# A change to a kernel

A Trainium2 kernel in Tile. Each change is traced through the code before it is run; then its result is given, and at the end why.

## The inputs

From the reference program:

~~~python
D_MODEL = 2048
BATCH = 1
SEQ = 256
DEPTH = 2
DEC_BATCH = 1
DEC_SEQ = 64
PAST_LEN = 256
CHUNK = 64
N_EVEN = (DEPTH + 1) // 2
N_ODD = DEPTH // 2
EPS = 1e-6
SSM_HEAD_DIM = 64
SSM_INNER = D_MODEL
SSM_HEADS = SSM_INNER // SSM_HEAD_DIM
SSM_GROUPS = 4
SSM_STATE = 128
SSM_CONV = 4
SSM_CONV_DIM = SSM_INNER + 2 * SSM_GROUPS * SSM_STATE
ATT_HEAD_DIM = 64
ATT_INNER = D_MODEL
ATT_HEADS = ATT_INNER // ATT_HEAD_DIM
ATT_KV_HEADS = 8
ATT_GROUP = ATT_HEADS // ATT_KV_HEADS
KV_DIM = ATT_KV_HEADS * ATT_HEAD_DIM
WINDOW = 128
CONV_WIDTH = 2 * D_MODEL
SHORT_CONV = 3
EVEN_PROJ = 2 * SSM_INNER + 2 * SSM_GROUPS * SSM_STATE + SSM_HEADS + 2 * ATT_INNER + 2 * KV_DIM
EVEN_MIX = SSM_INNER + ATT_INNER
kernel_name = "hybrid_ssd_swa_shortconv_stream_step"
_drawn_inputs = setup_inputs
def setup_inputs(seed: int = 0) -> dict:
    key = jax.random.key(seed)
    ks = jax.random.split(key, 32)
    def nrm(k, shape, s=1.0):
        return s * jax.random.normal(k, shape, jnp.float32)
    D = D_MODEL
    dt0 = jnp.exp(jax.random.uniform(ks[13], (N_EVEN, SSM_HEADS), jnp.float32, math.log(1e-3), math.log(1e-1)))
    return {
        'x_prompt': nrm(ks[0], (BATCH, SEQ, D)),
        'x_sample': nrm(ks[1], (DEC_BATCH, DEC_SEQ, D)),
        'c_prompt': nrm(ks[2], (BATCH, D)),
        'c_sample': nrm(ks[3], (DEC_BATCH, D)),
        'cache_k': nrm(ks[4], (N_EVEN, DEC_BATCH, WINDOW, ATT_KV_HEADS, ATT_HEAD_DIM)),
        'cache_v': nrm(ks[5], (N_EVEN, DEC_BATCH, WINDOW, ATT_KV_HEADS, ATT_HEAD_DIM)),
        'state_conv_a': nrm(ks[6], (N_EVEN, DEC_BATCH, SSM_CONV - 1, SSM_CONV_DIM)),
        'state_ssm': nrm(ks[7], (N_EVEN, DEC_BATCH, SSM_HEADS, SSM_HEAD_DIM, SSM_STATE), 0.1),
        'state_conv_c': nrm(ks[8], (N_ODD, DEC_BATCH, SHORT_CONV - 1, CONV_WIDTH)),
        'w_ada': nrm(ks[9], (DEPTH, D, 3 * D), D ** -0.5),
        'b_ada': nrm(ks[10], (DEPTH, 3 * D), 0.01),
        'norm_pre': 1.0 + nrm(ks[11], (DEPTH, D), 0.1),
        'norm_post': 1.0 + nrm(ks[12], (DEPTH, D), 0.1),
        'w_in_even': nrm(ks[14], (N_EVEN, D, EVEN_PROJ), D ** -0.5),
        'conv_a_w': nrm(ks[15], (N_EVEN, SSM_CONV, SSM_CONV_DIM), SSM_CONV ** -0.5),
        'conv_a_b': nrm(ks[16], (N_EVEN, SSM_CONV_DIM), 0.1),
        'dt_bias': dt0 + jnp.log(-jnp.expm1(-dt0)),
        'a_log': jnp.log(jax.random.uniform(ks[17], (N_EVEN, SSM_HEADS), jnp.float32, 1.0, 16.0)),
        'd_skip': 1.0 + nrm(ks[18], (N_EVEN, SSM_HEADS), 0.1),
        'norm_ssm': 1.0 + nrm(ks[19], (N_EVEN, SSM_INNER), 0.1),
        'sinks': nrm(ks[20], (N_EVEN, ATT_HEADS)),
        'w_out_even': nrm(ks[21], (N_EVEN, EVEN_MIX, D), EVEN_MIX ** -0.5),
        'w_in_odd': nrm(ks[22], (N_ODD, D, 4 * CONV_WIDTH), D ** -0.5),
        'conv_c_w': nrm(ks[23], (N_ODD, SHORT_CONV, CONV_WIDTH), SHORT_CONV ** -0.5),
        'w_out_odd': nrm(ks[24], (N_ODD, CONV_WIDTH, D), CONV_WIDTH ** -0.5),
    }
def setup_inputs(seed=0):
    import zlib
    import numpy as np
    out = dict(_drawn_inputs(seed))
    spreads = {}
    factors = {'sinks': 8.0}
    for name, (base, spread) in spreads.items():
        noise = np.random.default_rng([zlib.crc32(name.encode()), seed]).standard_normal(out[name].shape)
        drawn = base * np.exp(spread * noise) if base else spread * noise
        out[name] = __import__('jax').numpy.asarray(drawn.astype(out[name].dtype))
    for name, factor in factors.items():
        out[name] = (out[name] * factor).astype(out[name].dtype)
    return out
~~~

## The kernel

This version passes the check below. Parts that the changes do not touch are left out, as marked.

~~~python
from contextlib import ExitStack
import concourse.bass as bass
import concourse.tile as tile
from concourse import mybir
from concourse.masks import make_identity
from concourse._compat import with_exitstack
F32 = mybir.dt.float32
F32R = mybir.dt.float32r
I32 = mybir.dt.int32
AF = mybir.ActivationFunctionType
ALU = mybir.AluOpType
AX = mybir.AxisListType
PSUM = bass.MemoryType.PSUM
D = 2048
KT = D // 128
TP, TS = 256, 64
T = TP + TS
NH = 32
NEG = -1.0e30
EPS = 1e-6
LOOK = 2
SPE = 18
AHEAD = 3
RATE_0, RATE_A, RATE_B, RATE_C, RATE_D = 0.24, 0.55, 0.2, 0.6, 0.14
SEGS = ((0, 0, TP), (1, TP, T))
@with_exitstack
def hybrid_stream_step(ctx: ExitStack, tc: tile.TileContext, i, o):
    nc = tc.nc
    V, S, G, PE = nc.vector, nc.scalar, nc.gpsimd, nc.tensor
    const = ctx.enter_context(tc.tile_pool(name="const", bufs=1))
    wp = ctx.enter_context(tc.tile_pool(name="wp", bufs=3))
    act = ctx.enter_context(tc.tile_pool(name="act", bufs=21))
    psm = ctx.enter_context(tc.tile_pool(name="psm", bufs=3, space=PSUM))
    pss = ctx.enter_context(tc.tile_pool(name="pss", bufs=4, space=PSUM))
    psa = ctx.enter_context(tc.tile_pool(name="psa", bufs=1, space=PSUM))
    dram = ctx.enter_context(tc.tile_pool(name="dram", bufs=1, space=bass.MemoryType.DRAM))
    wk = ctx.enter_context(tc.tile_pool(name="wk", bufs=2))
    ev = ExitStack()
    sp = [ev.enter_context(tc.tile_pool(name="spe", bufs=SPE)), 512]
    def gtile(name, dt=F32):
        return act.tile([128, 4, T], dt, tag="G", name=name)
    def stile(shape, name):
        t = sp[0].tile([128, sp[1]], F32, tag="S", name=name)
        n = 1
        for d in shape[1:]:
            n *= d
        t = t[:, 0:n]
        if len(shape) == 3:
            t = t.rearrange("p (a b) -> p a b", a=shape[1])
        return t[0 : shape[0]]
    def mmps(name):
        return psm.tile([128, T], F32, tag="mm", name=name)
    def sps(shape, name):
        return pss.tile(shape, F32, tag="sm", name=name)
    def load(name, ap, pool=None, eng=None):
        t = (pool or const).tile(list(ap.shape), F32, name=name)
        (eng or nc.sync).dma_start(t, ap)
        return t
    cT = load("cT", i["cT"])
    xin = [gtile(f"x{g}") for g in range(4)]
    for g in range(4):
        nc.sync.dma_start(xin[g], i["xT"][:, 4 * g : 4 * g + 4, :])
    w0 = [act.tile([128, 4, 256], F32, tag="G", name=f"w0_{n}") for n in range(8)]
    for n in range(4):
        nc.sync.dma_start(w0[n], i["wada0"][n])
    early = [wp.tile([128, 16, 128], F32, tag="w", name=f"early{n}") for n in range(2)]
# ... lines 67 to 74 left out
    ident = const.tile([128, 128], F32, name="ident")
    make_identity(nc, ident)
    ones = const.tile([128, 128], F32, name="ones")
    V.memset(ones, 1.0)
    tri = const.tile([128, 128], F32, name="tri")
    G.affine_select(tri, ones, pattern=[[1, 128]], base=0, channel_multiplier=-1, compare_op=ALU.is_ge, fill=0.0)
    cs = const.tile([128, KT, 32], F32, name="cs")
    V.memset(cs, 0.0)
    S.activation(cs[:, :, 0:2], cT, AF.Silu)
    es = const.tile([128, 2, 32], F32, name="es")
    V.memset(es, 0.0)
    for s in range(2):
        V.memset(es[:, s, s : s + 1], 1.0)
    jobs, tasks, wait = [], [], [0]
    side = {"gen": None, "rate": 0.0, "due": 0.0}
    def tick():
        if side["gen"]:
            side["due"] += side["rate"]
            while side["due"] >= 1.0:
                side["due"] -= 1.0
                if next(side["gen"], None) is None:
                    side["gen"] = None
                    break
        if tasks:
            wait[0] -= 1
            if wait[0] <= 0:
                step()
    def step():
        w = next(tasks[0], None)
        if w is None:
            tasks.pop(0)
            w = 1
        wait[0] = w
    def run():
        for _ in jobs.pop(0)():
            tick()
    def flush():
        while jobs:
            run()
    def finish_tasks():
        while tasks:
            step()
    def finish_side():
        while side["gen"] and next(side["gen"], None) is not None:
            pass
        side["gen"] = None
    def split(dst_h, dst_l, src):
        S.activation(dst_h, src, AF.Copy)
        V.tensor_tensor(dst_l, src, dst_h.bitcast(F32), op=ALU.subtract)
    def block(src, name, entries, h, pool=wp):
        if early:
            w = early.pop(0)
        else:
            w = pool.tile([128, 16 if pool is wp else 8, 128], F32, tag="w" if pool is wp else "G", name=name)
            nc.sync.dma_start(w[:, 0 : len(entries), :], src)
        for hf in range(len(entries) // 8):
            wh = wp.tile([128, 8, 128], F32R, tag="wh", name=f"{name}h{hf}")
            wl = wp.tile([128, 8, 128], F32R, tag="wl", name=f"{name}l{hf}")
            split(wh, wl, w[:, 8 * hf : 8 * hf + 8, :])
            def mm(wh=wh, wl=wl, part=entries[8 * hf : 8 * hf + 8]):
                for n, (get, kt, st, en, then) in enumerate(part):
                    ps = get()
                    xh, xl = h[0][kt // 4][:, kt % 4, :], h[1][kt // 4][:, kt % 4, :]
                    PE.matmul(ps, lhsT=wh[:, n, :], rhs=xh, start=st, stop=False)
                    PE.matmul(ps, lhsT=wh[:, n, :], rhs=xl, start=False, stop=False)
                    PE.matmul(ps, lhsT=wl[:, n, :], rhs=xh, start=False, stop=en)
                    if then:
                        then(ps)
                    if n % 4 == 3:
                        yield
            jobs.append(mm)
            while len(jobs) > LOOK:
                run()
    def once(name, make=mmps):
        got = []
        def get():
            if not got:
                got.append(make(name))
            return got[0]
        return get
    def unit(src, name, h, then):
        get = once("p" + name)
        block(src, "w" + name, [(get, k, k == 0, k == 15, then if k == 15 else None) for k in range(16)], h)
    def pair(src, name, h, k0, then):
        en = []
        for n in range(2):
            get = once(f"p{name}{n}")
            en += [(get, k0 + k, k == 0, k == 7, then[n] if k == 7 else None) for k in range(8)]
        block(src, "w" + name, en, h)
    mod = [const.tile([128, 3, KT, 2], F32, name=f"mod{l}") for l in range(2)]
    ada_ps = {}
    def ada_pe(l, b, sub, make=None, end=True, raw=None):
        if sub == 0:
            ada_ps[b] = make(f"adap{b}")[:, 0:128] if make else psa.tile([128, 128], F32, tag="ada", name=f"adap{l}_{b}")
        ps = ada_ps[b]
        w = raw
        if raw is None:
            w = wp.tile([128, 4, 512], F32, tag="w", name=f"adaw{l}_{b}_{sub}")
            nc.sync.dma_start(w, i["wada"][l, b, sub])
        for k in range(4):
            kt = 4 * sub + k
            for q in range(4):
                PE.matmul(ps[32 * q : 32 * q + 32, :], lhsT=cs[:, kt, :],
                          rhs=(w[k] if raw else w[:, k, :])[:, 128 * q : 128 * q + 128],
                          start=kt == 0, stop=kt == 15)
        if sub == 3 and end:
            ada_end(l, b, ps)
    def ada_side(blocks):
        kts = [(l, b, kt) for l, b in blocks for kt in range(16)]
        raw = {}
        def fetch(n):
            if n < len(kts):
                l, b, kt = kts[n]
                raw[n] = stile([128, 512], f"adas{l}_{b}_{kt}")
                nc.sync.dma_start(raw[n], i["wada"][l, b, kt // 4, :, kt % 4, :])
        for n in range(AHEAD):
            fetch(n)
        yield 1
        acc = None
        for n, (l, b, kt) in enumerate(kts):
            fetch(n + AHEAD)
            w = raw.pop(n)
            if kt == 0:
                acc = [stile([128, 512], f"adac{l}_{b}_{s}") for s in range(2)]
            for s in range(2):
                c = cs[:, kt, s : s + 1]
                if kt == 0:
                    V.tensor_scalar(acc[s], w, c, None, op0=ALU.mult)
                else:
                    V.scalar_tensor_tensor(acc[s], w, c, acc[s], op0=ALU.mult, op1=ALU.add)
            if kt == 15:
                ps = psa.tile([128, 128], F32, tag="ada", name=f"adap{l}_{b}")
                for s in range(2):
                    for q in range(4):
                        PE.matmul(ps[32 * q : 32 * q + 32, :], lhsT=es[:, s, :],
                                  rhs=acc[s][:, 128 * q : 128 * q + 128], start=s == 0, stop=s == 1)
                ada_end(l, b, ps)
            yield 1
    def ada_end(l, b, ps, one=None):
        row = wk.tile([128, 128], F32, tag="arow", name=f"adar{l}_{b}_{one}")
        nr = 128 if one is None else 64
        S.activation(row[0:nr], ps[0:nr], AF.Copy)
        pt = sps([128, 128], f"adat{l}_{b}_{one}")
        PE.transpose(pt[:, 0:nr], row[0:nr], ident[0:nr, 0:nr])
        got = pt.rearrange("p (q s) -> p q s", q=4)[:, :, 0:2]
        if one is not None:
            for m in range(2):
                V.tensor_scalar(mod[0][:, m, one, :], got[:, m, :], bada[:, 0, m, one : one + 1],
                                gpre[:, 0, one : one + 1] if m else 1.0, op0=ALU.add, op1=ALU.mult)
        elif b < 8:
            dst = mod[l][:, 0:2, 2 * b : 2 * b + 2, :]
            bia = bada[:, l, 0:2, 2 * b : 2 * b + 2]
            V.tensor_tensor(dst, got.rearrange("p (m t) s -> p m t s", m=2),
                            bia.unsqueeze(3).to_broadcast([128, 2, 2, 2]), op=ALU.add)
            V.tensor_tensor(dst[:, 1], dst[:, 1],
                            gpre[:, l, 2 * b : 2 * b + 2].unsqueeze(2).to_broadcast([128, 2, 2]),
                            op=ALU.mult)
        else:
            t0 = 4 * (b - 8)
            dst = mod[l][:, 2, t0 : t0 + 4, :]
            V.tensor_tensor(dst, got, bada[:, l, 2, t0 : t0 + 4].unsqueeze(2).to_broadcast([128, 4, 2]),
                            op=ALU.add)
            V.tensor_tensor(dst, dst, gpost[:, l, t0 : t0 + 4].unsqueeze(2).to_broadcast([128, 4, 2]),
                            op=ALU.mult)
    TB = ((0, 0, 128), (128, 0, 128), (192, 64, 64))
    def rstd(ps, n, name, table=False):
        v = wk.tile([128, 3], F32, tag="rv", name=name + "v")
        vh = wk.tile([128, 3], F32, tag="rh", name=name + "h")
        y = wk.tile([128, 3], F32, tag="ry", name=name + "y")
        t = wk.tile([128, 3], F32, tag="rt", name=name + "t")
        V.tensor_scalar(v, ps, 1.0 / n, EPS, op0=ALU.mult, op1=ALU.add)
        V.tensor_scalar(vh, ps, -0.5 / n, -0.5 * EPS, op0=ALU.mult, op1=ALU.add)
        if table:
            S.activation(t, v, AF.Sqrt)
            V.reciprocal(y, t)
        else:
            V.tensor_scalar(t.bitcast(I32), v.bitcast(I32), 1, None, op0=ALU.logical_shift_right)
            V.tensor_scalar(y.bitcast(I32), t.bitcast(I32), -1.0, float(0x5F3759DF), op0=ALU.mult, op1=ALU.add)
        for _ in range(1 if table else 3):
            V.tensor_tensor(t, y, y, op=ALU.mult)
            V.tensor_tensor(t, t, vh, op=ALU.mult)
            V.scalar_tensor_tensor(y, t, 1.5, y, op0=ALU.add, op1=ALU.mult)
        dg = wk.tile([128, 3, 128], F32, tag="dg", name=name + "d", bufs=1)
        pb = sps([128, T], name + "b")
        for b, (t0, c0, n_) in enumerate(TB):
            V.tensor_scalar(dg[:, b, :], ident, y[:, b : b + 1], None, op0=ALU.mult)
            PE.matmul(pb[:, t0 + c0 : t0 + c0 + n_], lhsT=ones, rhs=dg[:, b, c0 : c0 + n_], start=True, stop=True)
        return pb
    def by_token(acc, name, one):
        ps = sps([128, 3], name)
        for b, (t0, _, _) in enumerate(TB):
            PE.matmul(ps[:, b : b + 1], lhsT=acc[:, t0 : t0 + 128], rhs=one, start=True, stop=True)
        return ps
    def sumsq(acc, t, first, name):
        sq = stile([128, T], name)
        S.activation(sq, t, AF.Square)
        if first:
            V.tensor_copy(acc, sq)
        else:
            V.tensor_tensor(acc, acc, sq, op=ALU.add)
    def modulate(xt, rs, l, k0, nk, h):
        for kt in range(k0, k0 + nk):
            g, k = kt // 4, kt % 4
            if k == 0:
                h[0].append(gtile(f"hh{l}_{g}", F32R))
                h[1].append(gtile(f"hl{l}_{g}", F32R))
            t = stile([128, T], f"mt{l}_{kt}")
            for s, a, b in SEGS:
                sc, sh = mod[l][:, 1, kt, s : s + 1], mod[l][:, 0, kt, s : s + 1]
                hi = h[0][g][:, k, a:b]
                V.scalar_tensor_tensor(t[:, a:b], xt[g][:, k, a:b], sc, rs[:, a:b], op0=ALU.mult, op1=ALU.mult)
                S.activation(hi, t[:, a:b], AF.Identity, bias=sh)
                V.scalar_tensor_tensor(h[1][g][:, k, a:b], t[:, a:b], sh, hi.bitcast(F32),
                                       op0=ALU.add, op1=ALU.subtract)
    first = [(0, b, sub) for b in range(8) for sub in range(4)]
    sums = [stile([128, T], f"ss{n}") for n in range(2)]
    for k in range(KT):
        sumsq(sums[k % 2], xin[k // 4][:, k % 4, :], k < 2, f"ss0_{k}")
    acc0 = sums[0]
    V.tensor_tensor(acc0, acc0, sums[1], op=ALU.add)
    rsb = stile([128, T], "rsb")
    S.activation(rsb, rstd(by_token(acc0, "ss0t", ones[:, 0:1]), D, "r0"), AF.Copy)
    del first[0:4]
    del first[-4:]
    def ada_first(t):
        ps = psa.tile([128, 128], F32, tag="ada", name=f"adaf{t}")
        for kt in range(16):
            for q in range(2):
                PE.matmul(ps[32 * q : 32 * q + 32, :], lhsT=cs[:, kt, :],
                          rhs=w0[4 * t + kt // 4][:, kt % 4, 128 * q : 128 * q + 128], start=kt == 0, stop=kt == 15)
        ada_end(0, 0, ps, t)
    ada_first(0)
    ep = ev.enter_context(tc.tile_pool(name="ep", bufs=1))
    kT = [stile([128, 448], f"kT{p}") for p in range(4)]
    vt = [stile([128 if n < 3 else 64, 512], f"vt{n}") for n in range(4)]
    for p in range(4):
        G.dma_start(kT[p][:, 256:384], i["cachekT"][:, p, :])
    G.dma_start(vt[2], i["cachev"])
    sinks = load("sinks", i["sinksT"], ep, G)
    cw = load("cw", i["convaw"], ep, G)
    cb = load("cb", i["convab"], ep, G)
    dskip = load("dskip", i["dskipT"], ep, G)
    nssm = load("nssm", i["normssm"], ep, G)
    dtb = load("dtb", i["dtb"], ep, G)
    cprev = load("cprev", i["cprev"], ep, G)
    alog = ep.tile([128, NH], F32, name="alog")
    G.dma_start(alog, i["alog"].to_broadcast([128, NH]))
    nca = ep.tile([128, 24, 2, 3], F32, name="nca")
    h0 = ([], [])
    acc = [gtile(f"acc{g}") for g in range(2)]
    qps = {p: act.tile([128, 5, 4, 64], F32, tag="G", name=f"q{p}") for p in range(2)}
    gps = {p: gtile(f"g{p}") for p in range(2)}
    PIECES = ((0, 1), (1, 1), (2, 2), (4, 4), (8, 4), (12, 4))
    def start_unit(n, ps, j):
        g, u = n // 4, n % 4
        if g < 2:
            a = dst = acc[g][:, u, :]
        elif g % 2 == 0:
            a = dst = qps[g // 2 - 1][:, :, u, :]
            ps = ps.rearrange("p (c t) -> p c t", c=5)
        else:
            a = dst = gps[g // 2 - 1][:, u, :]
        if j == 0:
            S.activation(a, ps, AF.Copy)
            return
        end = j == len(PIECES) - 1
        if end and g == 0:
            for s0, s1, d0 in ((0, 256, 0), (256, 320, 384)):
                V.tensor_tensor(kT[u][:, d0 : d0 + s1 - s0], ps[:, s0:s1], a[:, s0:s1], op=ALU.add)
            G.dma_start(o["nk"][:, u, 0, :], kT[u][:, 128:256])
            G.dma_start(o["nk"][:, u, 1, :], kT[u][:, 320:448])
            return
        if end and g == 1:
            dst = stile([128, T], f"vT{u}")
        V.tensor_tensor(dst, ps, a, op=ALU.add)
        if end and g == 1:
            for m, t0, nt in ((0, 0, 128), (1, 128, 128), (3, 256, 64)):
                pt = sps([128, 128], f"vp{u}_{m}")
                PE.transpose(pt[0:nt, :], dst[:, t0 : t0 + nt], ident)
                S.activation(vt[m][:, 128 * u : 128 * u + 128], pt[0:nt, :], AF.Copy)
    modulate(xin, rsb, 0, 0, 1, h0)
    for j, (k0, nk) in enumerate(PIECES):
        nxt = PIECES[j + 1] if j + 1 < len(PIECES) else None
        left = [2 * nxt[1] if nxt and j else 0]
        aside = j == len(PIECES) - 2
        if aside:
            left[0] -= 4
        if j == 1:
            side["gen"], side["rate"] = ada_side([(0, 7)]), RATE_0
        total = left[0]
        def then(n, ps, j=j, left=left, total=total, nxt=nxt):
            start_unit(n, ps, j)
            if j == 0 and n == 8:
                ada_first(1)
                modulate(xin, rsb, 0, 1, 1, h0)
            while left[0] and (total - left[0]) < total * (n + 1) / 19:
                ada_pe(*first.pop(0))
                left[0] -= 1
                if not left[0] and not aside:
                    modulate(xin, rsb, 0, *nxt, h0)
            if aside and n == 17:
                finish_side()
                modulate(xin, rsb, 0, *nxt, h0)
        src = i["ws1"][k0] if nk == 1 else i["ws2"] if nk == 2 else i["ws4"][k0 // 4 - 1]
        nu = 8 if nk == 1 else 16 // nk
        for g in range(24 // nu):
            en = []
            for u in range(nu):
                n = nu * g + u
                get = once(f"s{j}_{n}")
                en += [(get, k0 + k, k == 0, k == nk - 1,
                        (lambda ps, n=n, f=then: f(n, ps)) if k == nk - 1 else None) for k in range(nk)]
            block(src[g], f"ws{j}{g}", en, h0, act if j < 2 else wp)
    side["gen"] = ada_side([(0, b) for b in range(8, 12)] + [(1, b) for b in range(5)])
    later = [(1, b, sub) for b in range(5, 8) for sub in range(4)]
    side["rate"] = RATE_A
    CH = (
        (0, 0, 64, 0, ((0, 64),)),
        (64, 0, 128, 0, ((0, 128),)),
        (128, 0, 192, 0, ((0, 128), (1, 64))),
        (192, 64, 192, 64, ((0, 128), (1, 128))),
        (256, 256, 192, 0, ((2, 128), (3, 64))),
    )
    yah, yal = [None] * 4, [None] * 4
    def attention(p):
        qp, gp = qps.pop(p), gps.pop(p)
        S.activation(gp, gp, AF.Silu)
        ya = gtile(f"ya{p}")
        sk = sinks[:, p, :]
        prs = {}
        def scores(c):
            q0, k0, nk, c0, vb = CH[c]
            nm = f"{p}_{c}"
            ss = [sps([128, 2, 256], f"s{nm}{h}") for h in range(2)]
            for u in range(2):
                for h in range(2):
                    PE.matmul(ss[h][:, u, 0:nk], lhsT=qp[64 * h : 64 * h + 64, c, 2 * u : 2 * u + 2, :],
                              rhs=kT[p][64 * h : 64 * h + 64, k0 : k0 + nk], start=True, stop=True)
            mx = wk.tile([128, 4], F32, tag="mx", bufs=4, name=f"mx{nm}")
            for h in range(2):
                V.tensor_reduce(mx[:, 2 * h : 2 * h + 2], ss[h][:, :, 0:nk], axis=AX.X, op=ALU.max)
            V.scalar_tensor_tensor(mx, mx, 0.125, sk, op0=ALU.mult, op1=ALU.max)
            V.tensor_scalar(mx, mx, -1.0, None, op0=ALU.mult)
            pe = wk.tile([128, 4], F32, tag="es", bufs=4, name=f"es{nm}")
            V.tensor_tensor(pe, sk, mx, op=ALU.add)
            pr = [stile([128, 2, 256], f"pr{nm}{h}") for h in range(2)]
            sm = wk.tile([128, 4], F32, tag="sum", bufs=4, name=f"sum{nm}")
            for u in range(4):
                S.activation(pr[u // 2][:, u % 2, c0 : c0 + nk], ss[u // 2][:, u % 2, 0:nk], AF.Exp,
                             bias=mx[:, u : u + 1], scale=0.125, accum_out=sm[:, u : u + 1])
            S.activation(pe, pe, AF.Exp)
# ... lines 426 to 430 left out
            for h in range(2):
                V.tensor_tensor(pr[h][:, :, c0 : c0 + nk], pr[h][:, :, c0 : c0 + nk],
                                sm[:, 2 * h : 2 * h + 2].unsqueeze(2).to_broadcast([128, 2, nk]), op=ALU.mult)
            prs[c] = pr
        def turn(c):
            pr = prs.pop(c)
            pts = []
            for n, (_, kk) in enumerate(CH[c][4]):
                pp = sps([128, 4, 128], f"pt{p}_{c}{n}")
                for u in range(4):
                    PE.transpose(pp[0:kk, u, :], pr[u // 2][:, u % 2, 128 * n : 128 * n + kk], ident)
                pt = stile([128, 4, 128], f"pts{p}_{c}{n}")
                (S.activation(pt[0:kk], pp[0:kk], AF.Copy) if n == 0 else V.tensor_copy(pt[0:kk], pp[0:kk]))
                pts.append(pt)
            prs[c] = pts
        def values(c):
            pts, q0, vb = prs.pop(c), CH[c][0], CH[c][4]
            po = sps([128, 4, 64], f"o{p}_{c}")
            for n, (b, kk) in enumerate(vb):
                for h in range(2):
                    d0 = 128 * p + 64 * h
                    PE.matmul(po[64 * h : 64 * h + 64], lhsT=vt[b][0:kk, d0 : d0 + 64],
                              rhs=pts[n][0:kk, 2 * h : 2 * h + 2, :], start=n == 0, stop=n == len(vb) - 1)
            V.tensor_tensor(ya[:, :, q0 : q0 + 64], po, gp[:, :, q0 : q0 + 64], op=ALU.mult)
        for n in range(7):
            if n < 5:
                scores(n)
            yield 1
            if n >= 2:
                values(n - 2)
            yield 1
            if 1 <= n < 6:
                turn(n - 1)
            yield 1
        yah[p], yal[p] = gtile(f"yah{p}", F32R), gtile(f"yal{p}", F32R)
        split(yah[p], yal[p], ya)
    wie = i["wie"]
    flush()
    G.dma_start(o["nv"][0], vt[1])
    G.dma_start(o["nv"][1, 0:64], vt[2][64:128, :])
    G.dma_start(o["nv"][1, 64:128], vt[3])
    tasks += [attention(0), attention(1)]
    for p in range(2, 4):
        qps[p] = act.tile([128, 5, 4, 64], F32, tag="G", name=f"q{p}")
        gps[p] = gtile(f"g{p}")
        for r in range(8):
            def then(ps, p=p, r=r):
                if r < 4:
                    S.activation(qps[p][:, :, r, :], ps.rearrange("p (c t) -> p c t", c=5), AF.Copy)
                else:
                    S.activation(gps[p][:, r - 4, :], ps, AF.Copy)
                if r == 7:
                    tasks.append(attention(p))
            unit(wie[8 * p - 16 + r], f"q{p}{r}", h0, then)
    BL = ((0, 128), (128, 128), (256, 64))
    acs_b = dram.tile([3, NH, 128], F32, name="acs_b")
    acs_t = dram.tile([NH, T], F32, name="acs_t")
    dt = ep.tile([128, 3, NH], F32, name="dt")
    acum = ep.tile([128, 3, NH], F32, name="acum")
    te = ep.tile([128, 3, NH], F32, name="te")
    dec = ep.tile([128, 3, NH], F32, name="dec")
    def steps(ps):
        dtr = stile([32, T], "dtr")
        V.tensor_scalar(dtr, ps[0:32, :], dtb[:, 0:1], None, op0=ALU.add)
        tasks.append(time_steps(dtr))
    def time_steps(dtr):
        yield 1
        pd = sps([128, 3, NH], "dtp")
        V.memset(dt, 0.0)
        for b, (t0, nt) in enumerate(BL):
            PE.transpose(pd[0:nt, b, :], dtr[:, t0 : t0 + nt], ident[0:32, 0:32])
            V.tensor_copy(dt[0:nt, b, :], pd[0:nt, b, :])
        yield 1
        e_ = stile([128, 3, NH], "spe")
        s_ = stile([128, 3, NH], "sps")
        q_ = stile([128, 3, NH], "spq")
        S.activation(e_, dt, AF.Abs)
        S.activation(e_, e_, AF.Exp, scale=-1.0)
        V.tensor_scalar(s_, e_, 2.0, None, op0=ALU.add)
        V.reciprocal(s_, s_)
        V.tensor_tensor(s_, s_, e_, op=ALU.mult)
        V.tensor_tensor(q_, s_, s_, op=ALU.mult)
        V.tensor_scalar(e_, q_, 2.0 / 17, 2.0 / 15, op0=ALU.mult, op1=ALU.add)
        for n in (13, 11, 9, 7, 5, 3, 1):
            V.tensor_tensor(e_, e_, q_, op=ALU.mult)
            V.tensor_scalar(e_, e_, 2.0 / n, None, op0=ALU.add)
        V.tensor_tensor(e_, e_, s_, op=ALU.mult)
        V.scalar_tensor_tensor(dt, dt, 0.0, e_, op0=ALU.max, op1=ALU.add)
        ealog = stile([128, NH], "ealog")
        S.activation(ealog, alog, AF.Exp)
        dta = stile([128, 3, NH], "dta")
        V.scalar_tensor_tensor(dta, dt, -1.0, ealog.unsqueeze(1).to_broadcast([128, 3, NH]),
                               op0=ALU.mult, op1=ALU.mult)
        V.memset(dta[64:128, 2, :], 0.0)
        yield 5
        acp = sps([128, 2, 3, NH], "acp")
        PE.matmul(acp[:, 0], lhsT=tri, rhs=dta, start=True, stop=True)
        PE.matmul(acp[:, 1], lhsT=ones, rhs=dta, start=True, stop=True)
        V.tensor_copy(acum, acp[:, 0])
        V.tensor_tensor(te, acp[:, 1], acum, op=ALU.subtract)
        S.activation(te, te, AF.Exp)
        S.activation(dec, acp[:, 1], AF.Exp)
        V.tensor_scalar(acum, acum, -1.0, None, op0=ALU.mult)
        atp = sps([32, T], "atp")
        for b, (t0, nt) in enumerate(BL):
            PE.matmul(atp[:, t0 : t0 + nt], lhsT=dta[0:nt, b, :], rhs=tri[0:nt, 0:nt], start=True, stop=True)
        at = stile([32, T], "acumT")
        V.tensor_copy(at, atp)
        G.dma_start(acs_t, at)
        for b, (t0, nt) in enumerate(BL):
            G.dma_start(acs_b[b, :, 0:nt], at[:, t0 : t0 + nt])
    unit(wie[16], "dt", h0, steps)
    bTs, cTs, xss, zs = {}, {}, {}, {}
    def conv(ci, dst):
        def then(ps):
            xp = stile([128, 326], f"xp{ci}")
            G.memset(xp[:, 0:3], 0.0)
            G.tensor_copy(xp[:, 259:262], cprev[:, ci, :])
            S.activation(xp[:, 3:259], ps[:, 0:256], AF.Copy)
            S.activation(xp[:, 262:326], ps[:, 256:320], AF.Copy)
            G.tensor_copy(nca[:, ci, 0, :], xp[:, 256:259])
            G.tensor_copy(nca[:, ci, 1, :], xp[:, 323:326])
            cv = stile([128, 323], f"cv{ci}")
            S.activation(cv, xp[:, 0:323], AF.Identity, scale=cw[:, ci, 0:1], bias=cb[:, ci : ci + 1])
            for n in range(1, 3):
                V.scalar_tensor_tensor(cv, xp[:, n : n + 323], cw[:, ci, n : n + 1], cv, op0=ALU.mult, op1=ALU.add)
            for d0, c0, n in ((0, 0, 256), (256, 259, 64)):
                V.scalar_tensor_tensor(dst[:, d0 : d0 + n], xp[:, c0 + 3 : c0 + 3 + n], cw[:, ci, 3:4],
                                       cv[:, c0 : c0 + n], op0=ALU.mult, op1=ALU.add)
        return then
    ysh, ysl = [None] * 4, [None] * 4
    def ssd(g):
        bT, cT_, xs, z = bTs.pop(g), cTs.pop(g), xss.pop(g), zs.pop(g)
        hs = slice(8 * g, 8 * g + 8)
        sgs, xds, xws, bts, hst = {}, {}, {}, {}, [None]
        y = gtile(f"y{g}")
        def fetch(b):
            t0, nt = BL[b]
            sgs[b] = [stile([128, 4, 128], f"sg{g}_{b}{n}")[0:nt, :, 0:nt] for n in range(2)]
            for n in range(2):
                sg = sgs[b][n]
                h0_ = 8 * g + 4 * n
                G.dma_start(sg, acs_b[b : b + 1, h0_ : h0_ + 4, 0:nt].to_broadcast([nt, 4, nt]))
                G.affine_select(sg, sg, pattern=[[0, 4], [1, nt]], base=0, channel_multiplier=-1,
                                compare_op=ALU.is_ge, fill=NEG)
        def decay(b):
            nt = BL[b][1]
            for n in range(2):
                for h in range(4):
                    hd = 8 * g + 4 * n + h
                    S.activation(sgs[b][n][:, h, :], sgs[b][n][:, h, :], AF.Exp, bias=acum[0:nt, b, hd : hd + 1])
        def inputs(b):
            t0, nt = BL[b]
            nm = f"{g}_{b}"
            bc = [nt, 8, 64]
            px = sps([128, 8, 64], "px" + nm)
            for n in range(4):
                PE.transpose(px[0:nt, 2 * n : 2 * n + 2, :], xs[:, n, t0 : t0 + nt], ident)
            xds[b] = stile([128, 8, 64], "xd" + nm)[0:nt]
            V.tensor_tensor(xds[b], px[0:nt], dt[0:nt, b, hs].unsqueeze(2).to_broadcast(bc), op=ALU.mult)
            xws[b] = stile([128, 8, 64], "xw" + nm)[0:nt]
            V.tensor_tensor(xws[b], xds[b], te[0:nt, b, hs].unsqueeze(2).to_broadcast(bc), op=ALU.mult)
            pb = sps([128, 128], "pb" + nm)
            PE.transpose(pb[0:nt], bT[:, t0 : t0 + nt], ident)
            bts[b] = wk.tile([128, 128], F32, tag="bt", name="bt" + nm)
            S.activation(bts[b][0:nt], pb[0:nt], AF.Copy)
        def mix(b):
            t0, nt = BL[b]
            pcb = sps([128, 128], f"cb{g}_{b}")
            PE.matmul(pcb[0:nt, 0:nt], lhsT=bT[:, t0 : t0 + nt], rhs=cT_[:, t0 : t0 + nt], start=True, stop=True)
            for sg in sgs[b]:
                V.tensor_tensor(sg, sg, pcb[0:nt, 0:nt].unsqueeze(1).to_broadcast([nt, 4, nt]), op=ALU.mult)
        def outputs(b):
            t0, nt = BL[b]
            xd, sg = xds.pop(b), sgs.pop(b)
            yc = y[:, :, t0 : t0 + nt]
            if b == 2:
                hst[0] = stile([128, 8, 64], f"hs{g}")
                G.dma_start(hst[0], i["ssmT"][:, hs, :])
            if b:
                po = sps([128, 4, 128], f"yo{g}_{b}")[:, :, 0:nt]
                for n in range(4):
                    PE.matmul(po[:, n, :], lhsT=hst[0][:, 2 * n : 2 * n + 2, :], rhs=cT_[:, t0 : t0 + nt],
                              start=True, stop=True)
                for n in range(2):
                    V.tensor_tensor(yc[:, 2 * n : 2 * n + 2], po[:, 2 * n : 2 * n + 2],
                                    ea[n][:, :, t0 - 128 : t0 - 128 + nt], op=ALU.mult)
            pd = sps([128, 4, 128], f"yd{g}_{b}")[:, :, 0:nt]
            for h in range(8):
                PE.matmul(pd[64 * (h % 2) : 64 * (h % 2) + 64, h // 2, :], lhsT=xd[:, h, :],
                          rhs=sg[h // 4][:, h % 4, :], start=True, stop=True)
            if b:
                V.tensor_tensor(yc, yc, pd, op=ALU.add)
            else:
                S.activation(yc, pd, AF.Copy)
        def states(b):
            nt = BL[b][1]
            pst = sps([128, 8, 64], f"st{g}_{b}")
            PE.matmul(pst, lhsT=bts.pop(b)[0:nt, :], rhs=xws.pop(b), start=True, stop=True)
            hn = stile([128, 8, 64], f"h{g}_{b}")
            if b:
                V.tensor_tensor(hn, hst[0], dec[:, b, hs].unsqueeze(2).to_broadcast([128, 8, 64]), op=ALU.mult)
                V.tensor_tensor(hn, hn, pst, op=ALU.add)
                G.dma_start(o["nssm"][:, b - 1, hs, :], hn)
            else:
                S.activation(hn, pst, AF.Copy)
            hst[0] = hn
        fetch(0)
# ... lines 639 to 701 left out
    def group_z(g):
        zs[g] = gtile(f"z{g}")
        for n in range(4):
            unit(wie[17 + 10 * g + n], f"z{g}{n}", h0,
                 lambda ps, g=g, n=n: S.activation(zs[g][:, n, :], ps, AF.Copy))
    def group_xbc(g):
        bTs[g], cTs[g], xss[g] = stile([128, T], f"bT{g}"), stile([128, T], f"cT{g}"), gtile(f"xs{g}")
        for n in range(6):
            f = conv(16 + g, bTs[g]) if n == 0 else conv(20 + g, cTs[g]) if n == 1 else conv(4 * g + n - 2, xss[g][:, n - 2, :])
            def then(ps, f=f, n=n):
                f(ps)
                if n == 5:
                    tasks.append(ssd(g))
            unit(wie[21 + 10 * g + n], f"x{g}{n}", h0, then)
    group_z(0)
    ya = (yah, yal)
    for n in range(KT):
        def then(ps, n=n):
            if n % 4 == 0:
                ot[n // 4] = gtile(f"o{n // 4}")
            S.activation(ot[n // 4][:, n % 4, :], ps, AF.Copy)
# ... lines 723 to 730 left out
    facc = wk.tile([128, T], F32, tag="facc", name="facc0", bufs=1)
    def close(n, l, ps):
        t = ot[n // 4][:, n % 4, :]
        V.tensor_tensor(t, ps, t, op=ALU.add)
        sumsq(facc, t, n == 0, f"fq{l}{n}")
        if n == KT - 3:
            S.activation(wk.tile([128, 1], F32, tag="rt", name=f"table{l}"), facc[:, 0:1], AF.Sqrt)
        for s, a, b in SEGS:
            S.activation(t[:, a:b], t[:, a:b], AF.Identity, scale=mod[l][:, 2, n, s : s + 1])
    def add(n, ps):
        t = ot[n // 4][:, n % 4, :]
        V.tensor_tensor(t, ps, t, op=ALU.add)
# ... lines 743 to 759 left out
    od = ctx.enter_context(tc.tile_pool(name="od", bufs=1))
    sp[:] = ctx.enter_context(tc.tile_pool(name="spo", bufs=11)), 512
    x1 = [od.tile([128, 4, T], F32, name=f"x1_{g}") for g in range(4)]
    ccw = load("ccw", i["convcw"], od, G)
    cprevc = load("cprevc", i["cprevc"], od, G)
    ncc = od.tile([128, 32, 2, 2], F32, name="ncc")
# ... lines 766 to 768 left out
        def start(ns):
            for n in ns:
                PE.matmul(pa[n], lhsT=ident, rhs=xs[n // 4][:, n % 4, :], start=True, stop=False)
        start(pe[0:2])
        sums = by_token(facc, f"rp{l}t", ones[:, 0:1])
# ... lines 774 to 817 left out
    def wc_block(j):
        en = []
        for n in range(4):
            en += [(p4[n], 4 * j + k, j == 0 and k == 0, j == 3 and k == 3,
                    (lambda ps, n=n: channels(0, n, ps)) if j == 3 and k == 3 else None) for k in range(4)]
        block(i["wc"][j], f"wc{j}", en, h1)
    pq = mmps("x1s")
    def square(n, t):
        sq = stile([128, T], f"x1q{n}")
        S.activation(sq, t, AF.Square)
        PE.matmul(pq, lhsT=ones, rhs=sq, start=n == 0, stop=n == KT - 1)
    def more(n=1):
        for _ in range(n):
            if later:
                ada_pe(*later.pop(0), make=mmps, end=False)
# ... lines 833 to 837 left out
    sums = by_token(row, "r1t", ones[0:1, 0:1])
# ... lines 839 to 846 left out
    for c in range(32):
        if c % 4 == 0:
            def fresh(c=c):
                for m in range(2):
                    yo[m][c // 4 % 4] = gtile(f"y{m}{c}", F32R)
                return iter(())
# ... lines 853 to 860 left out
        if c == 15:
            for n in range(KT):
                def then(ps, n=n):
                    if n % 4 == 0:
                        ot[n // 4] = gtile(f"oo{n // 4}")
                    S.activation(ot[n // 4][:, n % 4, :], ps, AF.Copy)
                unit(i["woo"][n, 0], f"od{n}", yo, then)
    facc = wk.tile([128, T], F32, tag="facc", name="facc1", bufs=1)
# ... lines 869 to 873 left out
    def store(n, t):
        if n >= 12:
            nc.sync.dma_start(o["y"][:, n : n + 1, :], x1[3][:, n - 12 : n - 11, :])
        elif n % 2:
            nc.sync.dma_start(o["y"][:, n - 1 : n + 1, :], x1[n // 4][:, n % 4 - 1 : n % 4 + 1, :])
    residual(1, x1, store, [PE, G, V, G] * 3 + [PE, G, G, V])
def _layout(a):
# ... lines 881 to 883 left out
    def units(w, cols):
        k = w.shape[0] // 128
        return c(w.reshape(k, 128, w.shape[1])[:, :, cols].transpose(2, 1, 0, 3))
    def byfeat(v, *shape):
        return c(v.reshape(*shape, -1, 128).transpose(len(shape) + 1, *range(len(shape) + 1)))
    r = {}
# ... lines 890 to 896 left out
    r["wada"] = c(w[:, :, :, :, tiles, :].transpose(0, 4, 1, 3, 2, 5, 6)).reshape(2, 12, 4, 128, 4, 512)
# ... lines 898 to 917 left out
    wi = np.concatenate([a["w_in_even"][0], np.zeros((D, 1), np.float32)], 1)
    def pieces(w, nk):
        n = 16 // nk
        return w.reshape(-1, n, 128, n, nk, 128).transpose(3, 0, 2, 1, 4, 5).reshape(n, -1, 128, 16, 128)
# ... lines 922 to 951 left out
_OUTS = {
# ... lines 953 to 959 left out
def kernel(**inputs):
# ... lines 961 to 965 left out
    ins = {n: nc.dram_tensor(f"in_{n}", a.shape, F32, kind="ExternalInput").ap() for n, a in arrays.items()}
    outs = {n: nc.dram_tensor(f"out_{n}", s, F32, kind="ExternalOutput").ap() for n, s in _OUTS.items()}
# ... lines 968 to 973 left out
    nk = r["nk"].transpose(2, 3, 1, 0).reshape(2, 1, 1, 128, 8, 64)
    nv = r["nv"].reshape(2, 1, 1, 128, 8, 64)
    nca = r["nca"].transpose(2, 3, 1, 0).reshape(2, 1, 1, 3, 3072)
    nssm = r["nssm"].transpose(1, 2, 3, 0).reshape(2, 1, 1, 32, 64, 128)
    ncc = r["ncc"].transpose(2, 3, 1, 0).reshape(2, 1, 1, 2, 4096)
    first, second = ([c(v[s]) for v in (nk, nv, nca, nssm, ncc)] for s in range(2))
    return (c(y[None, :TP]), c(y[None, TP:]), *first, *second)
~~~

## The check

Each version is built for the chip and then run in the instruction-level simulator with its race detector on. The run must end, and the outputs must be finite and agree with the reference within bounds. A version can fail by a data race, a semaphore race, a deadlock, NaN or inf, wrong values, a read of memory that it has not written, or a refusal by the build. The simulator fills memory that was never written with NaN and refuses most reads of bytes that still belong to an earlier tile. Tile gives a tile its slot at its first write; tiles of one tag take their slots in the order in which the code first writes them, while other ready work may be reordered; a deadlock over slots is found when the kernel is built. The race detector takes semaphore waits and drains, with what follows from them, as order. Queue order serves between TensorE's matmuls and transposes, except in the row-tile case below; on another engine it does not order a compute instruction's write after an earlier compute instruction's read, whatever the distance. It also counts as data races, when nothing orders them, two engines on one PSUM bank and 32-partition quadrant, reads included; two matmuls from different row tiles of one tiling mode into one bank and quadrant; and two Pool instructions in which different Q7 cores both read or both write the same 16 partitions, the cores being counted from each operand's start partition. A wait on an engine's compute instruction covers its earlier compute instructions. Most reads of SBUF or PSUM bytes last written under another tensor's name are refused, padding included.

## Change 1, to the kernel above

~~~diff
--- before.py
+++ after.py
@@ -237,13 +237,16 @@
             V.tensor_tensor(dst, dst, gpost[:, l, t0 : t0 + 4].unsqueeze(2).to_broadcast([128, 4, 2]),
                             op=ALU.mult)
     TB = ((0, 0, 128), (128, 0, 128), (192, 64, 64))
-    def rstd(ps, n, name, table=False):
+    def rstd(ps, n, name, table=False, base=None):
         v = wk.tile([128, 3], F32, tag="rv", name=name + "v")
         vh = wk.tile([128, 3], F32, tag="rh", name=name + "h")
         y = wk.tile([128, 3], F32, tag="ry", name=name + "y")
         t = wk.tile([128, 3], F32, tag="rt", name=name + "t")
-        V.tensor_scalar(v, ps, 1.0 / n, EPS, op0=ALU.mult, op1=ALU.add)
-        V.tensor_scalar(vh, ps, -0.5 / n, -0.5 * EPS, op0=ALU.mult, op1=ALU.add)
+        if base is None:
+            V.tensor_scalar(v, ps, 1.0 / n, EPS, op0=ALU.mult, op1=ALU.add)
+        else:
+            V.scalar_tensor_tensor(v, ps, 1.0 / n, base, op0=ALU.mult, op1=ALU.add)
+        V.tensor_scalar(vh, v, -0.5, None, op0=ALU.mult)
         if table:
             S.activation(t, v, AF.Sqrt)
             V.reciprocal(y, t)
@@ -265,6 +268,10 @@
         for b, (t0, _, _) in enumerate(TB):
             PE.matmul(ps[:, b : b + 1], lhsT=acc[:, t0 : t0 + 128], rhs=one, start=True, stop=True)
         return ps
+    def mean(ps, n, name):
+        b = wk.tile([128, 3], F32, tag="rb", name=name)
+        V.tensor_scalar(b, ps, 1.0 / n, EPS, op0=ALU.mult, op1=ALU.add)
+        return b
     def sumsq(acc, t, first, name):
         sq = stile([128, T], name)
         S.activation(sq, t, AF.Square)
@@ -290,12 +297,25 @@
     sums = [stile([128, T], f"ss{n}") for n in range(2)]
     for k in range(KT):
         sumsq(sums[k % 2], xin[k // 4][:, k % 4, :], k < 2, f"ss0_{k}")
-    acc0 = sums[0]
-    V.tensor_tensor(acc0, acc0, sums[1], op=ALU.add)
+    S.activation(wk.tile([128, 1], F32, tag="rt", name="table"), cs[:, 0, 0:1], AF.Sqrt)
+    base = mean(by_token(sums[0], "ss0a", ones[:, 0:1]), D, "r0m")
+    rsp = rstd(by_token(sums[1], "ss0t", ones[:, 0:1]), D, "r0", True, base)
     rsb = stile([128, T], "rsb")
-    S.activation(rsb, rstd(by_token(acc0, "ss0t", ones[:, 0:1]), D, "r0"), AF.Copy)
+    S.activation(rsb, rsp, AF.Copy)
     del first[0:4]
     del first[-4:]
+    fetched = []
+    def ada_fetch(depth):
+        while first and len(fetched) < depth:
+            q = first.pop(0)
+            t = [act.tile([128, 2, 512], F32, tag="G", name=f"adaw{q[1]}_{q[2]}{m}") for m in range(2)]
+            for m in range(2):
+                nc.sync.dma_start(t[m], i["wada"][q[0], q[1], q[2]][:, 2 * m : 2 * m + 2, :])
+            fetched.append((q, [t[k // 2][:, k % 2, :] for k in range(4)]))
+    def ada_next(depth):
+        q, raw = fetched.pop(0)
+        ada_pe(*q, raw=raw)
+        ada_fetch(depth)
     def ada_first(t):
         ps = psa.tile([128, 128], F32, tag="ada", name=f"adaf{t}")
         for kt in range(16):
@@ -307,18 +327,20 @@
     ep = ev.enter_context(tc.tile_pool(name="ep", bufs=1))
     kT = [stile([128, 448], f"kT{p}") for p in range(4)]
     vt = [stile([128 if n < 3 else 64, 512], f"vt{n}") for n in range(4)]
-    for p in range(4):
-        G.dma_start(kT[p][:, 256:384], i["cachekT"][:, p, :])
-    G.dma_start(vt[2], i["cachev"])
-    sinks = load("sinks", i["sinksT"], ep, G)
-    cw = load("cw", i["convaw"], ep, G)
-    cb = load("cb", i["convab"], ep, G)
-    dskip = load("dskip", i["dskipT"], ep, G)
-    nssm = load("nssm", i["normssm"], ep, G)
-    dtb = load("dtb", i["dtb"], ep, G)
-    cprev = load("cprev", i["cprev"], ep, G)
+    sinks, cw, cb, dskip, nssm, cprev = (ep.tile(list(i[n].shape), F32, name=n) for n in
+                                         ("sinksT", "convaw", "convab", "dskipT", "normssm", "cprev"))
+    dtb = ep.tile([64, 1], F32, name="dtb")
     alog = ep.tile([128, NH], F32, name="alog")
-    G.dma_start(alog, i["alog"].to_broadcast([128, NH]))
+    def load_later():
+        for p in range(4):
+            G.dma_start(kT[p][:, 256:384], i["cachekT"][:, p, :])
+        G.dma_start(vt[2], i["cachev"])
+        G.memset(dtb, 0.0)
+        G.dma_start(dtb[0:32], i["dtb"])
+        for t, n in ((sinks, "sinksT"), (cw, "convaw"), (cb, "convab"), (dskip, "dskipT"), (nssm, "normssm"),
+                     (cprev, "cprev")):
+            G.dma_start(t, i[n])
+        G.dma_start(alog, i["alog"].to_broadcast([128, NH]))
     nca = ep.tile([128, 24, 2, 3], F32, name="nca")
     h0 = ([], [])
     acc = [gtile(f"acc{g}") for g in range(2)]
@@ -342,7 +364,10 @@
             for s0, s1, d0 in ((0, 256, 0), (256, 320, 384)):
                 V.tensor_tensor(kT[u][:, d0 : d0 + s1 - s0], ps[:, s0:s1], a[:, s0:s1], op=ALU.add)
             G.dma_start(o["nk"][:, u, 0, :], kT[u][:, 128:256])
-            G.dma_start(o["nk"][:, u, 1, :], kT[u][:, 320:448])
+            gate = G.dma_start(o["nk"][:, u, 1, :], kT[u][:, 320:448])
+            if u == 0:
+                with tc.issue_after(gate.ins):
+                    load_later()
             return
         if end and g == 1:
             dst = stile([128, T], f"vT{u}")
@@ -352,7 +377,8 @@
                 pt = sps([128, 128], f"vp{u}_{m}")
                 PE.transpose(pt[0:nt, :], dst[:, t0 : t0 + nt], ident)
                 S.activation(vt[m][:, 128 * u : 128 * u + 128], pt[0:nt, :], AF.Copy)
-    modulate(xin, rsb, 0, 0, 1, h0)
+    DEPTH = (1, 2, 4, 3, 2, 0)
+    modulate(xin, rsp, 0, 0, 1, h0)
     for j, (k0, nk) in enumerate(PIECES):
         nxt = PIECES[j + 1] if j + 1 < len(PIECES) else None
         left = [2 * nxt[1] if nxt and j else 0]
@@ -367,21 +393,25 @@
             if j == 0 and n == 8:
                 ada_first(1)
                 modulate(xin, rsb, 0, 1, 1, h0)
+                ada_fetch(DEPTH[0])
             while left[0] and (total - left[0]) < total * (n + 1) / 19:
-                ada_pe(*first.pop(0))
-                left[0] -= 1
+                for _ in range(2 if j > 1 else 1):
+                    ada_next(DEPTH[j])
+                    left[0] -= 1
                 if not left[0] and not aside:
                     modulate(xin, rsb, 0, *nxt, h0)
             if aside and n == 17:
                 finish_side()
                 modulate(xin, rsb, 0, *nxt, h0)
+        if j:
+            ada_fetch(DEPTH[j])
         src = i["ws1"][k0] if nk == 1 else i["ws2"] if nk == 2 else i["ws4"][k0 // 4 - 1]
         nu = 8 if nk == 1 else 16 // nk
         for g in range(24 // nu):
             en = []
             for u in range(nu):
                 n = nu * g + u
-                get = once(f"s{j}_{n}")
+                get = once(f"s{j}_{n}", mmps if n % 5 < 3 else lambda name: sps([128, T], name))
                 en += [(get, k0 + k, k == 0, k == nk - 1,
                         (lambda ps, n=n, f=then: f(n, ps)) if k == nk - 1 else None) for k in range(nk)]
             block(src[g], f"ws{j}{g}", en, h0, act if j < 2 else wp)
@@ -489,16 +519,18 @@
     acum = ep.tile([128, 3, NH], F32, name="acum")
     te = ep.tile([128, 3, NH], F32, name="te")
     dec = ep.tile([128, 3, NH], F32, name="dec")
+    two = ep.tile([64, NH], F32, name="two")
+    V.tensor_tensor(two, ident[0:64, 0:32], ident[0:64, 32:64], op=ALU.add)
     def steps(ps):
-        dtr = stile([32, T], "dtr")
-        V.tensor_scalar(dtr, ps[0:32, :], dtb[:, 0:1], None, op0=ALU.add)
+        dtr = stile([64, T], "dtr")
+        V.tensor_scalar(dtr, ps[0:64, :], dtb[:, 0:1], None, op0=ALU.add)
         tasks.append(time_steps(dtr))
     def time_steps(dtr):
         yield 1
         pd = sps([128, 3, NH], "dtp")
         V.memset(dt, 0.0)
         for b, (t0, nt) in enumerate(BL):
-            PE.transpose(pd[0:nt, b, :], dtr[:, t0 : t0 + nt], ident[0:32, 0:32])
+            PE.matmul(pd[0:nt, b, :], lhsT=dtr[:, t0 : t0 + nt], rhs=two, start=True, stop=True)
             V.tensor_copy(dt[0:nt, b, :], pd[0:nt, b, :])
         yield 1
         e_ = stile([128, 3, NH], "spe")
@@ -539,7 +571,30 @@
         G.dma_start(acs_t, at)
         for b, (t0, nt) in enumerate(BL):
             G.dma_start(acs_b[b, :, 0:nt], at[:, t0 : t0 + nt])
-    unit(wie[16], "dt", h0, steps)
+    def dt_unit(src, h, then):
+        w = wp.tile([128, 16, 128], F32, tag="w", name="wdt")
+        nc.sync.dma_start(w, src)
+        get = once("pdt")
+        for hf in range(2):
+            wh = wp.tile([128, 8, 128], F32R, tag="wh", name=f"wdt{hf}")
+            part = w[:, 8 * hf : 8 * hf + 8, :]
+            S.activation(wh, part, AF.Copy)
+            V.tensor_tensor(wh[:, :, 32:64], part[:, :, 0:32], wh[:, :, 0:32].bitcast(F32), op=ALU.subtract)
+            def mm(hf=hf, wh=wh):
+                ps = get()
+                for n in range(8):
+                    kt = 8 * hf + n
+                    for m in range(2):
+                        PE.matmul(ps[0:96], lhsT=wh[:, n, 0:96], rhs=h[m][kt // 4][:, kt % 4, :],
+                                  start=kt == 0 and m == 0, stop=kt == 15 and m == 1)
+                    if n % 4 == 3:
+                        yield
+                if hf:
+                    then(ps)
+            jobs.append(mm)
+            while len(jobs) > LOOK:
+                run()
+    dt_unit(wie[16], h0, steps)
     bTs, cTs, xss, zs = {}, {}, {}, {}
     def conv(ci, dst):
         def then(ps):
~~~

### Trace

1. Hunks, in order.
 - `rstd`: new `base`; `vh` now comes from `v`. Tags "rv", "rh".
 - `mean`: new wk tag "rb", [128, 3].
 - Start of the norm: a dummy Sqrt into tag "rt", two `by_token` PSUM results, `rsp` kept in PSUM, `rsb` as its copy.
 - `ada_fetch`, `ada_next`: two tag "G" tiles for each fetched sub-block.
 - Constants: ep tiles allocated by name, `dtb` now [64, 1], DMAs moved into `load_later`.
 - `start_unit`: `gate` DMA for u = 0, then `load_later` under `issue_after`.
 - `DEPTH`; the first `modulate` reads `rsp`; `then` takes `ada_next` in twos when j > 1.
 - `get`: some units use pss instead of psm.
 - `two`, `dtr` of 64 rows, matmul in place of the transpose.
 - `dt_unit`: one "wh" tile carries high and low columns; output is `ps[0:96]`.

2. `rstd` arithmetic. v = (sums1)/n + (sums0/n + EPS), which equals the former mean plus EPS. vh = -0.5·v equals the former -0.5/n·ps - 0.5·EPS. `V.scalar_tensor_tensor(v, ps, 1.0 / n, base, ...)` has one PSUM tensor (`ps`) and one SBUF tensor (`base`). The Trainium skill's page on PSUM allows at most one PSUM tensor input for VectorE, so the operands are legal. With table=True, one Newton step follows Sqrt and reciprocal: y·(1.5 + vh·y²). Values hold.

3. The dummy Sqrt reads `cs[:, 0, 0:1]`, written by Silu. Could a negative Silu value give a NaN that matters? The [128, 1] tile has no reader. The printed `table{l}` activation instead uses `facc`, a sum of squares, whereas `cs` is signed, so NaN can be produced on the way. Silu of a normal draw is negative about half the time, so `AF.Sqrt` of it is NaN on many partitions. Whether the check counts a NaN in a tile that nobody reads is not stated for intermediates. The tag "rt" slot is later fully written by `t` before it is read. This stays open as a minor risk.

4. `modulate(xin, rsp, 0, 0, 1, h0)`: `V.scalar_tensor_tensor(t, xt, sc, rs)` takes one PSUM tensor, `rs`, with scalar `sc` in SBUF. That is legal. `rsp` covers columns 0:128, 128:256 and 256:320 by TB: t0+c0 = 0, 128, 256 with n_ = 128, 128, 64. The segments 0:256 and 256:320 are therefore written.

5. `ada_fetch` supply. `first` has 32 entries; 4 go at the head and 4 at the tail, leaving 24. Demand by j: j=1 takes 2·2 = 4, j=2 takes 8, j=3 takes 8, j=4 takes 8-4 = 4. The sum is 24. Steps of two when j > 1 divide 8, 8 and 4, so `left[0]` reaches 0 exactly. At j=0, n=8 `ada_fetch(DEPTH[0])` adds no entry, because two are fetched by then. At j=1 the depth is 2, and each `ada_next` pops before it refills, so the queue is never empty while demand remains.

6. Slots of tag "G", 21 in all. Before j=2 consumes: xin 4, h 2, acc/q/g 6, and ada depth 4 × 2 = 8, which is 20. The next `modulate` of k=4 needs two more. By then xin[0] has been fully read by the k=3 modulate and the fetched tiles have been drained by two sub-blocks, which leaves room. At j=3: xin 2, h 4 to 6, 6, ada 8 and then 6, at most 20. At j=4: h 6 with ada 6 or fewer, then h 8 with ada 0, beside the 6 and the last xin. At j=0 the eight w0 tiles are alive with xin 4: 12, plus h 2 and three 8-entry block tiles make 17. Then acc, q and g come in one at a time, acc 2 and q0 by n=8, for 20. `ada_first(1)` then releases w0[4:8]. No cycle shows.

7. `get` with `sps([128, T], name)`: [128, 320] fp32 is 1280 bytes, one bank. pss has 4 slots, and each unit is evacuated by `start_unit` at its last k. n % 5 < 3 picks psm. The two pools have separate banks, so nothing is shared.

8. Who writes `kT[0]` now? The writers are `V.tensor_tensor(kT[u][:, d0 : d0 + s1 - s0], ...)` over ((0, 256, 0), (256, 320, 384)), and the cache DMA `G.dma_start(kT[p][:, 256:384], i["cachekT"][:, p, :])`. By hand for u = 0: the first trip writes columns 0:256, the second writes 384:448. Columns 256:384 come from the cache DMA alone.

9. Who reads it first? `G.dma_start(o["nk"][:, u, 0, :], kT[u][:, 128:256])` reads written columns. Then `gate = G.dma_start(o["nk"][:, u, 1, :], kT[u][:, 320:448])` reads 320:384 and 384:448. Is 320:384 written? `load_later` is called only in `if u == 0:` after `gate`, and the earlier block `for p in range(4): G.dma_start(kT[p]...)` is removed. No other printed line writes 256:384.

10. Could the dependence turn the order round? Tile records accesses in the order the code traces them, so the later cache DMA becomes a write after the read by `gate`. `tc.issue_after(gate.ins)` adds a further edge placing the loads behind `gate` on the same queue. Both keep `gate` first, on every schedule. The 64 columns 320:384 are 256 bytes per partition that `kT[0]` has not written. Its tag "S" slot is assigned at the V write in j=5, after many `mt`, `adas` and `adac` tiles have passed through the 18 slots. The bytes hold an earlier tile's data or the NaN fill.

11. Do u = 1, 2, 3 suffer the same? They come at n = 1, 2, 3 after `load_later` has been traced at n = 0, so their columns 256:384 are written first. Only u = 0 is hit.

12. `dt_unit`. S writes all 128 columns of `wh`; V then rewrites 32:64 with w[0:32] - high[0:32]. The matmul gives partitions 0:32 high·(xh+xl) and 32:64 low·(xh+xl). `two[p]` is 1 at column p mod 32, so the matmul sums both halves. `dtb` is zeroed over 64 rows and loaded in rows 0:32, so the bias is added once. Columns 64:96 are written by S and never used. `pd` is 3·32·4 = 384 bytes, within one bank; each group starts and stops in one matmul.

13. Weighing. The Sqrt of signed values is a doubtful, earlier point, but its result has no reader. The read of `kT[0][:, 320:384]` in `gate` is certain on every schedule and precedes its only writer. The forecast is that the run stops at a read of bytes that `kT0` has not written.

Verdict before the run: it reads memory that it has not written, or goes out of bounds (chance of passing: 3 in 100).

### Result

The version was refused by the build.

~~~text
AssertionError: Valid range for Sqrt on the Scalar Engine is [0.0, 3.32306998946229e35], got -0.16343537
~~~

## Trying a fix

Step 3 found it but rated it minor: -0.16343537 is a negative Silu value in `cs[:, 0, 0:1]`, below the 0.0 that the dummy `AF.Sqrt` accepts. `sums[0]` holds sums of squares, so it fits. Step 9's unwritten `kT[0][:, 320:384]` lies behind it and is mended too.

~~~diff
--- before.py
+++ after.py
@@ -298,5 +298,5 @@
     for k in range(KT):
         sumsq(sums[k % 2], xin[k // 4][:, k % 4, :], k < 2, f"ss0_{k}")
-    S.activation(wk.tile([128, 1], F32, tag="rt", name="table"), cs[:, 0, 0:1], AF.Sqrt)
+    S.activation(wk.tile([128, 1], F32, tag="rt", name="table"), sums[0][:, 0:1], AF.Sqrt)
     base = mean(by_token(sums[0], "ss0a", ones[:, 0:1]), D, "r0m")
     rsp = rstd(by_token(sums[1], "ss0t", ones[:, 0:1]), D, "r0", True, base)
@@ -364,9 +364,9 @@
             for s0, s1, d0 in ((0, 256, 0), (256, 320, 384)):
                 V.tensor_tensor(kT[u][:, d0 : d0 + s1 - s0], ps[:, s0:s1], a[:, s0:s1], op=ALU.add)
-            G.dma_start(o["nk"][:, u, 0, :], kT[u][:, 128:256])
-            gate = G.dma_start(o["nk"][:, u, 1, :], kT[u][:, 320:448])
+            gate = G.dma_start(o["nk"][:, u, 0, :], kT[u][:, 128:256])
             if u == 0:
                 with tc.issue_after(gate.ins):
                     load_later()
+            G.dma_start(o["nk"][:, u, 1, :], kT[u][:, 320:448])
             return
         if end and g == 1:
~~~

The Sqrt now reads a nonnegative sum, inside the range. The gate becomes the store of `kT[0][:, 128:256]`, which V has written; the cache load of 256:384 is traced next, so the store of 320:448 waits for it. No tile is added, and the loads stay deferred. The remaining risk is a fault elsewhere in the large change, in the tag "G" slots or in `dt_unit`, though recounts of both find none. Chance of passing: 80 in 100.

The patched version passed the check.

The run confirms that both faults are gone for the check; the patched version was not run on a chip. The patch cures them. Neither hunk was run alone, so the run does not show that the `gate` hunk was needed; the code does. The Sqrt now waits for the last addition into `sums[0]`, and the deferred loads follow one store instead of two. `ones[:, 0:1]` would serve the Sqrt as well.

## Why change 1 failed

The rule that decides is the range for Sqrt on ScalarE, and it comes from the message alone. It applies to an instruction whether or not its result has a reader. Before the change the first `rstd` ran with `table=False` and used no Sqrt, and the printed early activation `table{l}` reads `facc`, a sum of squares.

The second fault follows from the check's own rule that memory must be written before it is read. Formerly the cache DMAs into `kT[p][:, 256:384]` were traced before `start_unit` read any of these tiles. No run reached this fault by itself.

On a chip. The build refuses this version, so no program exists and nothing reaches a chip.

The trace in hindsight. Step 3 found the right line and derived the negative input, then set it aside because the [128, 1] tile has no reader, and step 13 ranked it as "doubtful". It was assumed that only a value that someone reads can fail. The input's sign was already settled by `AF.Silu` and the normal draw, and the check as printed lists NaN as a failure without asking for a reader; the instruction also comes well before the `gate` DMA. That sufficed to rank it first, though the range itself came only with the message.

Steps 8 to 11 describe a second fault that the printed code supports. The build stopped before it could show.

Step 6 counted "G" slots loosely: it takes all eight w0 tiles as alive at j = 0, although nothing reads w0[0:4] after `ada_first(0)`. It says that two sub-blocks have drained the fetched tiles before the `modulate` of k = 4, although each `ada_next(DEPTH[j])` refills the queue to four sub-blocks at j = 2. The release of xin[0] alone makes the room: xin 3, h 4, acc/q/g 6 and ada 8 are 21. It also counts three 8-entry block tiles at j = 0, although `block` first pops the tiles of `early`, which come from `wp`, and `early` is created with two. No deadlock follows from any of these; the patched version keeps the same tiles and passed. Step 12 says that columns 64:96 of `wh` are never used: the matmul does read them through `lhsT=wh[:, n, 0:96]`, and it is their result, `ps[64:96]`, that nothing reads.

To carry over. When a change adds a ScalarE activation, including a dummy one that only loads a table early, check the sign and range of its operand against the function's domain, even if nothing reads the result.
